# A change to a kernel

A Trainium2 kernel in raw Bass. Each change is traced through the code before it is run; then its result is given, and at the end why.

## The inputs

From the reference program:

~~~python
D_MODEL = 1024
BATCH = 1
SEQ = 256
DEPTH = 2
CTX_LEN = 256
GRID_W = 64
N_HEADS = 8
QK_NOPE = 64
QK_ROPE = 32
QK_DIM = QK_NOPE + QK_ROPE
V_DIM = 64
Q_LORA = 384
KV_LORA = 256
ROPE_BASE = 10000.0
Q_BLOCK = 128
ATTN_W = N_HEADS * V_DIM
ATTN_SCALE = QK_DIM ** -0.5
POOL_WINDOWS = (2, 4, 8, 16)
POOL_GROUPS = 4
POOL_GC = 128
POOL_W = POOL_GROUPS * POOL_GC
FFT_GROUPS = 4
FFT_GC = 128
FFT_W = FFT_GROUPS * FFT_GC
N_BRANCH = 3
OFF_Q = 0
OFF_KV = OFF_Q + Q_LORA
OFF_KR = OFF_KV + KV_LORA
OFF_POOL = OFF_KR + QK_ROPE
OFF_FFT = OFF_POOL + POOL_W
OFF_GATE = OFF_FFT + FFT_W
IN_COLS = OFF_GATE + N_BRANCH * D_MODEL
D_FF = 2816
N_EXPERTS = 8
TOP_K = 2
D_FF_EXPERT = 2816
N_DENSE = (DEPTH + 1) // 2
N_MOE = DEPTH // 2
EPS = 1e-6
kernel_name = "hybrid_mla_pool_fourier_moe_dit"
_drawn_inputs = setup_inputs
def setup_inputs(seed: int = 0) -> dict:
    key = jax.random.key(seed)
    ks = iter(jax.random.split(key, 40))
    D = D_MODEL
    def nrm(shape, scale):
        return jax.random.normal(next(ks), shape, jnp.float32) * scale
    def gain(shape):
        return 1.0 + nrm(shape, 0.02)
    return {
        'x': nrm((BATCH, SEQ, D), 1.0),
        'c': nrm((BATCH, D), 1.0),
        'ctx': nrm((BATCH, CTX_LEN, D), 1.0),
        'c_ctx': nrm((D,), 1.0),
        'w_mod': nrm((DEPTH, D, 6 * D), 0.5 * D ** -0.5),
        'b_mod': nrm((DEPTH, 6 * D), 0.02),
        'g_norm1': gain((DEPTH, D)),
        'w_in': nrm((DEPTH, D, IN_COLS), D ** -0.5),
        'b_gate': nrm((DEPTH, N_BRANCH * D), 0.02),
        'g_q': gain((DEPTH, Q_LORA)),
        'w_uq': nrm((DEPTH, Q_LORA, N_HEADS, QK_DIM), Q_LORA ** -0.5),
        'g_kv': gain((DEPTH, KV_LORA)),
        'w_ukv': nrm((DEPTH, KV_LORA, N_HEADS, QK_NOPE + V_DIM), KV_LORA ** -0.5),
        'w_pool': nrm((DEPTH, POOL_GROUPS, POOL_GC, POOL_GC), POOL_GC ** -0.5),
        's_pool': 1.0 + nrm((DEPTH, POOL_W), 0.1),
        'w_oa': nrm((DEPTH, ATTN_W, D), ATTN_W ** -0.5),
        'w_ob': nrm((DEPTH, POOL_W, D), POOL_W ** -0.5),
        'w_oc': nrm((DEPTH, FFT_W, D), FFT_W ** -0.5),
        'w_out': nrm((DEPTH, D, D), D ** -0.5),
        'g_norm2': gain((DEPTH, D)),
        'ffn_w1': nrm((N_DENSE, D, D_FF), D ** -0.5),
        'ffn_w3': nrm((N_DENSE, D, D_FF), D ** -0.5),
        'ffn_w2': nrm((N_DENSE, D_FF, D), D_FF ** -0.5),
        'moe_router': nrm((N_MOE, D, N_EXPERTS), D ** -0.5),
        'moe_bias': nrm((N_MOE, N_EXPERTS), 0.01),
        'moe_w1': nrm((N_MOE, N_EXPERTS, D, D_FF_EXPERT), D ** -0.5),
        'moe_w3': nrm((N_MOE, N_EXPERTS, D, D_FF_EXPERT), D ** -0.5),
        'moe_w2': nrm((N_MOE, N_EXPERTS, D_FF_EXPERT, D), D_FF_EXPERT ** -0.5),
        'g_final': gain((D,)),
    }
def setup_inputs(seed=0):
    import zlib
    import numpy as np
    out = dict(_drawn_inputs(seed))
    spreads = {}
    factors = {'ctx': 3.38,
     'g_norm1': 5.706,
     'b_gate': 8.0,
     'g_q': 8.0,
     'g_kv': 8.0,
     'g_norm2': 3.626,
     'moe_bias': 3.604,
     'g_final': 2.732}
    for name, (base, spread) in spreads.items():
        noise = np.random.default_rng([zlib.crc32(name.encode()), seed]).standard_normal(out[name].shape)
        drawn = base * np.exp(spread * noise) if base else spread * noise
        out[name] = __import__('jax').numpy.asarray(drawn.astype(out[name].dtype))
    for name, factor in factors.items():
        out[name] = (out[name] * factor).astype(out[name].dtype)
    return out
~~~

## The kernel

This version passes the check below. Parts that the changes do not touch are left out, as marked.

~~~python
import concourse.bass as bass
from concourse import mybir
from concourse.alu_op_type import AluOpType as ALU
ACT = mybir.ActivationFunctionType
F32 = mybir.dt.float32
F32R = mybir.dt.float32r
I32 = mybir.dt.int32
U32 = mybir.dt.uint32
AX = mybir.AxisListType.X
P = 128
D = 1024
KD = D // P
SEQ = 256
T = 2 * SEQ
DEPTH = 2
HEADS = 8
NOPE = 64
# ... lines 18 to 23 left out
KKV = KV_LORA // P
# ... lines 25 to 33 left out
EXPERTS = 8
EPS = 1e-6
MODS = 6 * KD
SPLIT_BLOCKS = 16
DIRECT_BLOCKS = 8
STAGE = 14
# ... lines 40 to 42 left out
TOK = 32
# ... lines 44 to 50 left out
HALF = SEQ // 2
# ... lines 52 to 55 left out
UP_FIRST = 12
DOWN = [list(range(UP_FIRST)), list(range(UP_FIRST, NF))]
USLOTS = UP_FIRST
PAIR = 2
SLOTS = 96
# ... lines 61 to 66 stand in the diff
BLOCKS = [hw // TOK for hw in HWS]
STARTS = [QUADS * sum(HWS[:c]) for c in range(CHUNKS)]
assert QUADS * sum(HWS) == FF
DOWNS = [[(0, b) for b in range(8)], [(1, b) for b in range(6)], [(1, 6)] + [(2, b) for b in range(7)]]
assert sum(DOWNS, []) == [(c, b) for c in range(CHUNKS) for b in range(BLOCKS[c])]
UNITS = CHUNKS * KD + sum(BLOCKS) // 2
MOE_UNITS = EXPERTS * UNITS
# ... lines 74 to 76 left out
    at = UNITS * x - len(DOWNS[-1]) // 2 if x else 0
# ... lines 78 to 84 left out
LAST_DOWN = MOE_UNITS - len(DOWNS[-1]) // 2
def unit_columns(w):
    x = (w + len(DOWNS[-1]) // 2) // UNITS
    for at, kind, c in expert_steps(x):
# ... lines 89 to 100 left out
                tiles += [(("down", half, j), len(ks)) for j in range(KD)]
# ... lines 102 to 105 left out
        self.first, self.step, at, ends = {}, {}, 0, set()
# ... lines 107 to 115 left out
        self.blocks = at
        self.units = at // SPLIT_BLOCKS
# ... lines 118 to 129 left out
EARLY_MODS = 2 * KD
# ... lines 131 to 138 left out
MOD_TILES = [(0, j) for j in range(EARLY_MODS, MODS)] + [(1, j) for j in range(MODS)]
# ... lines 140 to 170 left out
    "t_full": _ITEMS, "pT": _ITEMS, "pv": _ITEMS, "br_a": 2 * HEADS,
    "gate": KD * BRANCHES, "o_full": KD * BRANCHES, "o_used": KD * BRANCHES, "y_add": 2 * KD,
    "y_hi": KD, "y_lo": KD, "x_mix": KD,
}
_CHUNKS = EXPERTS * CHUNKS
# ... lines 176 to 183 stand in the diff
    out, seen = [], set()
    def add(item):
        if item not in seen:
            seen.add(item)
            out.append(item)
# ... lines 189 to 211 left out
                    tile("down", half, j)
    assert len(out) == walk.units + len(direct_at)
    return out
def build(nc, A):
# ... lines 216 to 220 left out
    class Region:
        def __init__(self, at):
            self.at = at
        def line(self):
            self.at = -(-self.at // LINE) * LINE
        def take(self, name, shape, dtype=F32):
            size = 4
            for n in shape[1:]:
                size *= n
            if size >= LINE:
                self.line()
            t = nc.alloc_sbuf_tensor_at(name, shape, dtype, offset=self.at)
            self.at = -(-(self.at + size) // 32) * 32
            assert self.at <= end, (name, self.at - end)
            return t
    fixed = Region(base)
    xT = fixed.take("xT", [P, KD, T])
    y_rows = Region(base).take("y_rows", [P, KD, T], F32R)
    ones = fixed.take("ones", [P, P])
    ident = fixed.take("ident", [P, P])
    iota = fixed.take("iota", [P, P])
    before = fixed.take("before", [P, P])
# ... lines 243 to 245 left out
    mod = fixed.take("mod", [P, DEPTH, 2, MODS])
    b_mod = fixed.take("b_mod", [P, DEPTH, MODS])
    gains = fixed.take("gains", [P, 2 * DEPTH + 1, KD])
    coef = fixed.take("coef", [P, 2 * DEPTH, 2, KD])
# ... lines 250 to 287 left out
    dense.at = tables_at + 18 * LINE
# ... lines 289 to 317 left out
    nr = Region(free)
# ... lines 319 to 341 left out
    ff = Region(free)
    u_hi = ff.take("u_hi", [P, USLOTS, T], F32R)
    u_lo = ff.take("u_lo", [P, USLOTS, T], F32R)
    ft = ff.take("ft", [P, 2, T])
    fu = ff.take("fu", [P, 2, T])
    ex = Region(phase)
    estage = ex.take("estage", [P, STAGE, 4 * 512])
# ... lines 349 to 355 stand in the diff
    rt_top = htok.take("rt_top", [P, 2, 8])
    rt_index = htok.take("rt_index", [P, 2, 8], U32)
    rt_indexf = htok.take("rt_indexf", [P, 2, 8])
    rt_one = htok.take("rt_one", [P, 2, 2, EXPERTS])
    rt_w = htok.take("rt_w", [P, 2, 5])
    comb = htok.take("comb", [P, 2, 2 * EXPERTS])
    mask = htok.take("mask", [P, 2, EXPERTS])
# ... lines 363 to 374 stand in the diff
        "in": Region(br_at + 2 * KB * T * 4).take("junk_in", [P, D]),
        "gate": Region(rt_at).take("junk_gate", [P, D]),
        "upu": Region(dw_at).take("junk_ffn", [P, D]),
    }
    junk["out"], junk["down"] = junk["gate"], junk["upu"]
    ps = [nc.alloc_psum_tensor(f"ps{b}", [P, 512], F32) for b in range(8)]
# ... lines 381 to 384 left out
    def S(name):
        if name not in sems:
            sems[name] = nc.alloc_semaphore(name)
        return sems[name]
# ... lines 389 to 418 left out
    def earlier(name, layer):
        return FIRST_LAYER[name] if layer else 0
    def passed(name, p):
        return FIRST_PASS[name] * p
    def pool_bank(g):
# ... lines 424 to 435 stand in the diff
        return [t for t, _ in norms if t != "n2_1"].index(tag)
    def shared(tag, k):
        return k % 2 == 1 and tag in ("n1_0", "n2_0", "n1_1")
    def scaled(tag, k):
# ... lines 440 to 491 left out
        for at, (kind, n) in enumerate(load_order(walk, direct_at)):
# ... lines 493 to 520 left out
        for name, count, k in (("out_d", 2, 2), ("out_a", 2, 0), ("out_d", 4, 6), ("out_a", 4, 4)):
# ... lines 522 to 525 left out
    def _(act):
# ... lines 527 to 553 left out
        def norm(tag, first):
# ... lines 555 to 557 left out
            if tag == "fin":
                for n, k in enumerate((0, 1, 4, 5)):
                    act.wait_ge(S("fin_nt"), n // 2 + 1)
                    act.activation(o_fin[:, k, :], nt[:, n // 2, n % 2 * SEQ:n % 2 * SEQ + SEQ], ACT.Copy,
                                   scale=gains[:, 2 * DEPTH, k:k + 1]).then_inc(S("out_a"), 1)
# ... lines 563 to 601 left out
        for layer in range(DEPTH):
# ... lines 603 to 613 left out
            for j, name in enumerate(TILES):
# ... lines 615 to 634 left out
                if name == "q2":
                    for i in range(KKV + KQ):
# ... lines 637 to 641 left out
                        rows = pkv[:, i, :] if i < KKV else pq[:, i - KKV, s0:T]
# ... lines 643 to 648 left out
            def pooled(g):
                act.wait_ge(S("pool_full"), earlier("pool_full", layer) + g + 1)
                act.activation(br[:, 1, g, lc:T], pool_bank(g)[:, 0:T - lc], ACT.Copy,
                               scale=s_pool[:, layer, g:g + 1]).then_inc(S("br_b"), 1)
# ... lines 653 to 678 left out
            def exps(n):
# ... lines 680 to 683 left out
                act.activation(prob[:, n % 2, 0:keys], ps[2 + n % 2][:, 0:keys], ACT.Exp, scale=SCALE,
                               bias=stat[:, 1, n % 4:n % 4 + 1], accum_out=stat[:, 2, n % 4:n % 4 + 1])\
# ... lines 686 to 692 left out
            def gate_tanh(m):
# ... lines 694 to 700 left out
                act.activation(gate[:, 0:T - lc], ps[0][:, 0:T - lc], ACT.Tanh, scale=0.5,
                               bias=half_b[:, layer, b * KD + j:b * KD + j + 1]).then_inc(S("gate"), 1)
# ... lines 703 to 720 left out
            def merged_hi(j):
                act.wait_ge(S("y_add"), earlier("y_add", layer) + KD + j + 1)
                act.activation(ym_hi[:, j, lc:T], yacc[:, j, lc:T], ACT.Copy, scale=0.5).then_inc(S("y_hi"), 1)
# ... lines 724 to 737 left out
            if layer == 0:
                def hidden_hi(i):
                    act.wait_ge(S("fu"), i + 1)
                    if i >= USLOTS:
                        act.wait_ge(S("walked"), walk.tile("down", 0, KD - 1))
                    act.activation(u_hi[:, i % USLOTS, :], fu[:, i % 2, :], ACT.Copy).then_inc(S("u_hi"), 1)
                for half, ks in enumerate(DOWN):
# ... lines 745 to 754 left out
                    for j in range(KD):
                        split_hi(walk.units_up_to("down", half, j) + 1)
                        if half == 1:
                            square("n1_1", 0, j)
        for n in range(4):
            act.wait_ge(S("ht_full"), n + 1)
            act.wait_ge(S("norm_rstd"), nth("n2_1") + 1)
            act.activation(htok_hi[:, n % 2, n // 2 * 512:n // 2 * 512 + 512], ps[n][:, :], ACT.Copy, scale=rstd[:, n % 2:n % 2 + 1])\
# ... lines 763 to 791 stand in the diff
            def silu(c_, v0, x, c, upto):
                cc = x * CHUNKS + c
                act.wait_ge(used, passed("e_used", p) + v0 * STAGE + (STAGE + upto))
                for t in range(TILES_E):
                    act.activation(et[:, cc % 2, t * HWS[c]:(t + 1) * HWS[c]], up_bank(x, c, t)[:, 0:HWS[c]], ACT.Silu).then_inc(S("et"), 1)
            def expert(e, v0, c_, x):
                for w, kind, c in expert_steps(x):
                    if kind == "up":
                        silu(c_, v0, x, c, w + KD)
# ... lines 801 to 837 stand in the diff
            act.activation(y_rows[0:SLOTS, 2:4, 0:SEQ], y_d[0:SLOTS, :].rearrange("p (a c) -> p a c", a=2), ACT.Copy, scale=slot).then_inc(S(f"{tag}_hi"), 1)
        most_r = []
        experts(0)
        with act.If(most_r[0] > SLOTS):
# ... lines 842 to 849 left out
    def _(dve):
# ... lines 851 to 858 left out
        def inverse_root(tag, first):
            n = T - first
            dve.wait_ge(S("norm_ss"), summed(tag))
            dve.tensor_scalar(var[:, 0:n // P], bank(tag)[:, 0:n // P], 1.0 / D, EPS, ALU.mult, ALU.add).then_inc(S("norm_var"), 1)
# ... lines 863 to 870 left out
        def add_square(tag, first, k):
# ... lines 872 to 876 left out
            dve.tensor_tensor(sq[:, 0, 0:n], sq[:, 0, 0:n], sq[:, square_slot(tag, k), 0:n], ALU.add).then_inc(S("norm_add"), 1)
        def norm(tag, first):
# ... lines 879 to 882 left out
            if tag == "fin":
                for g in range(2):
                    dve.tensor_tensor(nt[:, g, :].rearrange("p (a t) -> p a t", a=2), xT[:, 4 * g:4 * g + 2, SEQ:T],
                                      bank(tag)[:, 0:SEQ].unsqueeze(1).to_broadcast([P, 2, SEQ]), ALU.mult).then_inc(S("fin_nt"), 1)
# ... lines 887 to 929 left out
        def early_mods(half):
            dve.wait_ge(S("mod_turned"), 2 * half + 2)
            cols = slice(GT * half, GT * half + GT)
            rows = ps[7][:, 0:2 * EARLY_MODS].rearrange("p (i j s) -> p i j s", s=2, i=2)
            bias = b_mod[:, 0, 0:EARLY_MODS].rearrange("p (i j) -> p i j", i=2)
# ... lines 935 to 952 left out
        def mod_units(*key):
            for _ in range(mod_plan().get(key, 0)):
                u = unit[0]
                dve.wait_ge(S(f"mod_in{u % 2}"), 16 * (u // 2 + 1))
                rows = gw[:, u % 2, :]
# ... lines 958 to 983 left out
        for layer in range(DEPTH):
# ... lines 985 to 1149 left out
                    dve.sem_inc(S("e_used"), FREED[0])
# ... lines 1151 to 1157 left out
                    dve.sem_inc(S("e_used"), FREED[1])
# ... lines 1159 to 1174 left out
                    dve.sem_inc(S("e_used"), FREED[2])
# ... lines 1176 to 1179 left out
            if layer == 0:
                for half, ks in enumerate(DOWN):
# ... lines 1182 to 1195 left out
                    for j in range(KD):
# ... lines 1197 to 1199 left out
                        dve.wait_ge(S("walked"), walk.tile("down", half, j))
# ... lines 1201 to 1218 left out
        def token_low(n):
            dve.wait_ge(S("htok_hi"), n + 1)
            dve.scalar_tensor_tensor(htok_lo[:, n % 2, n // 2 * 512:n // 2 * 512 + 512], ps[n][:, :], rstd[:, n % 2:n % 2 + 1],
                                     htok_hi[:, n % 2, n // 2 * 512:n // 2 * 512 + 512], ALU.mult, ALU.subtract).then_inc(S("htok_lo"), 1)
# ... lines 1223 to 1233 left out
        dve.tensor_tensor(mask[:, :, :], rt_one[:, :, 0, :], rt_one[:, :, 1, :], ALU.add).then_inc(S("mask"), 1)
# ... lines 1235 to 1248 left out
        def combine():
            dve.wait_ge(S("rt_exp"), 1)
            step(dve.memset(comb[:, :, :], 0.0))
            for t in range(2):
# ... lines 1253 to 1255 left out
                step(dve.tensor_scalar(comb[:, t, 0:EXPERTS], rt_one[:, t, 0, :], rt_w[:, t, 3:4], None, ALU.mult))
                step(dve.scalar_tensor_tensor(comb[:, t, 0:EXPERTS], rt_one[:, t, 1, :], rt_w[:, t, 4:5], comb[:, t, 0:EXPERTS], ALU.mult, ALU.add))
        def part_rows(done, count):
            for n, (b, q) in enumerate(((3, 3), (4, 0), (4, 3))):
                dve.tensor_copy(y_d[n * TOK:(n + 1) * TOK, :], ps[b][q * TOK:(q + 1) * TOK, :]).then_inc(done, 1)
            for n in (1, 2):
                rows = slice(n * TOK, (n + 1) * TOK)
# ... lines 1263 to 1279 stand in the diff
                                         y_rows[0:SLOTS, 0:2, 0:SEQ], ALU.mult, ALU.subtract).then_inc(S("y_lo_e"), 1)
                dve.wait_ge(S("y_hi_e"), at)
                dve.scalar_tensor_tensor(y_rows[0:SLOTS, 6:8, 0:SEQ], y_d[0:SLOTS, :].rearrange("p (a c) -> p a c", a=2), slot,
                                         y_rows[0:SLOTS, 2:4, 0:SEQ], ALU.mult, ALU.subtract).then_inc(S("y_lo_e"), 1)
            def add_rows(e, x, k4):
                dve.wait_ge(S("sc_full"), passed("sc_full", p) + e * 4 + (4 * x + k4 + 1))
                for i in range(2):
                    kk = 2 * k4 + i
                    dve.scalar_tensor_tensor(xT[:, kk, SEQ:T], ps[5 + k4 % 3][:, i * SEQ:(i + 1) * SEQ],
                                             mod[:, 1, 1, 5 * KD + kk:5 * KD + kk + 1], xT[:, kk, SEQ:T],
                                             ALU.mult, ALU.add).then_inc(S("x_add"), 1)
            def gated(c_, x, c):
                cc, n = x * CHUNKS + c, HWS[c]
                for t in range(TILES_E):
                    dve.wait_ge(S("et"), passed("et", p) + c_ * TILES_E + (TILES_E * cc + t + 1))
                    cols = slice(t * n, (t + 1) * n)
                    dve.tensor_tensor(eu[:, cc % 2, cols], et[:, cc % 2, cols], up_bank(x, c, t)[:, n:2 * n], ALU.mult).then_inc(S("eu"), 1)
                dve.wait_ge(S("eu"), passed("eu", p) + c_ * TILES_E + TILES_E * (cc + 1))
                dve.transpose(ehT[:, c, 0:TILES_E * n], eu[:, cc % 2, 0:TILES_E * n]).then_inc(S("ehT"), 1)
            def expert(e, v0, c_, x):
                for w, kind, c in expert_steps(x):
                    if kind == "up":
                        if c == 1 and x >= 1:
                            for k4 in range(3):
                                add_rows(e, x, k4)
                        gated(c_, x, c)
# ... lines 1306 to 1320 stand in the diff
                most_of_all()
            if p == 0:
# ... lines 1323 to 1346 stand in the diff
        def last_adds(tag, n):
            for k4 in range(KD // 2):
                dve.wait_ge(S(f"{tag}_sc"), 4 * n + k4 + 1)
                for i in range(2):
                    kk = 2 * k4 + i
                    dve.scalar_tensor_tensor(xT[:, kk, SEQ:T], ps[(5, 6, 7, 1)[k4]][:, i * SEQ:(i + 1) * SEQ],
                                             mod[:, 1, 1, 5 * KD + kk:5 * KD + kk + 1], xT[:, kk, SEQ:T],
                                             ALU.mult, ALU.add).then_inc(S(f"{tag}_add"), 1)
# ... lines 1355 to 1365 left out
    def _(pool):
# ... lines 1367 to 1372 left out
        for layer in range(DEPTH):
# ... lines 1374 to 1384 left out
            for g in range(GROUPS):
# ... lines 1386 to 1392 left out
                rows = pool_in[:, g, s0:2, :]
# ... lines 1394 to 1413 left out
    def _(pe):
        at = [0]
# ... lines 1416 to 1481 left out
        for layer in range(DEPTH):
# ... lines 1483 to 1641 left out
            def branch(m):
                b = MERGE[m][1]
                slot = direct_unit(("proj", layer, m // 2))
# ... lines 1645 to 1683 left out
            def token_rows(k):
                if k == 0:
                    pe.wait_ge(S("first_coef"), 6)
                for t in range(2):
                    rows = xT[:, k, SEQ + t * P:SEQ + (t + 1) * P]
# ... lines 1689 to 1692 left out
                for t in range(2):
                    rows = xT[:, k, SEQ + t * P:SEQ + (t + 1) * P]
# ... lines 1695 to 1755 left out
        keep_clock(5, CLOCK_ROUTE[1])
        def experts(p):
            used = S("e_used")
            if p >= 1:
# ... lines 1760 to 1806 stand in the diff
                return estage[:, LANDING[w % STAGE], :]
            def up(v0, w, x, c, kk):
# ... lines 1809 to 1815 stand in the diff
                at = (t * BLOCKS[c] + b) * TOK
                return ehT[:, c, at:at + TOK]
            def down(v0, w, d):
                for u in range(len(DOWNS[d]) // 2):
                    rows = landed(v0, w + u)
                    two = DOWNS[d][2 * u:2 * u + 2]
                    first, last = (d, u) == (0, 0), d == CHUNKS - 1 and u == len(DOWNS[d]) // 2 - 1
                    for i, (c, b) in enumerate(two):
                        for q in range(QUADS):
                            t, f = (q, 0) if q < TILES_E else (0, 1)
                            pe.matmul(ps[3][q * TOK:(q + 1) * TOK, :], turned(c, b, t), rows[:, i * D + f * 512:i * D + f * 512 + 512],
                                      start=(first and i == 0), stop=(last and i == 1))
                    for q in range(QUADS):
# ... lines 1829 to 1839 stand in the diff
                    for i in range(2):
# ... lines 1841 to 1848 stand in the diff
                    if kind == "up":
# ... lines 1850 to 1867 stand in the diff
                                pe.wait_ge(S("y_lo_e"), passed("y_lo_e", p) + e * 2 + 2 * x)
                            elif p >= 1:
# ... lines 1870 to 1903 stand in the diff
            ins = sum_squares("fin", SEQ, k, k == 0, k == KD - 1)
            if k == KD - 1:
                ins.then_inc(S("norm_ss"), 1)
        most_r = []
        experts(0)
        with pe.If(most_r[0] > SLOTS):
# ... lines 1910 to 1952 left out
def layout(i):
# ... lines 1954 to 1969 left out
        at = {"kv": off_kv, "q": 0, "fft": off_fft, "pool": off_pool}[name[:-1]] + g * P
        return w[:, at:at + P]
    split = []
    for key, _ in split_stream():
# ... lines 1974 to 1982 left out
        elif kind in ("upg", "upu"):
            w = i["ffn_w1" if kind == "upg" else "ffn_w3"][0]
            b = _blocks(w[:, key[1] * P:(key[1] + 1) * P])
        else:
            ks = DOWN[key[1]]
# ... lines 1988 to 1995 left out
    for key in direct_stream():
# ... lines 1997 to 2003 left out
        elif kind == "head":
            for x in range(2):
                h = 2 * key[2] + x
                q = i["w_uq"][layer][:, h, :]
                turned = q[:, NOPE:][:, partner]
# ... lines 2009 to 2020 left out
    turned = [i["w_mod"][layer][:, j * P:(j + 1) * P].T for layer, j in MOD_TILES]
    both = np.stack([i["moe_w1"][0], i["moe_w3"][0]], axis=0).reshape(2, EXPERTS, KD, P, FF)
    moe = np.zeros((MOE_UNITS, P, 2 * D), np.float32)
    for x in range(EXPERTS):
        downs = [(at, d) for at, kind, d in expert_steps(x) if kind == "down" and d < CHUNKS - 1]
        downs.append((UNITS * (x + 1) + KD - len(DOWNS[-1]) // 2 if x + 1 < EXPERTS else LAST_DOWN, CHUNKS - 1))
        for at, kind, c in expert_steps(x):
# ... lines 2028 to 2031 left out
        for at, d in downs:
# ... lines 2033 to 2059 left out
~~~

## The check

Each version is built for the chip and then run in the instruction-level simulator with its race detector on. The run must end, and the outputs must be finite and agree with the reference within bounds. A version can fail by a data race, a semaphore race, a deadlock, NaN or inf, wrong values, a read of memory that it has not written, or a refusal by the build. The simulator fills memory that was never written with NaN and refuses most reads of bytes that still belong to an earlier tile. The race detector takes semaphore waits and drains, with what follows from them, as order. Queue order serves between TensorE's matmuls and transposes, except in the row-tile case below; on another engine it does not order a compute instruction's write after an earlier compute instruction's read, whatever the distance. It also counts as data races, when nothing orders them, two engines on one PSUM bank and 32-partition quadrant, reads included; two matmuls from different row tiles of one tiling mode into one bank and quadrant; and two Pool instructions in which different Q7 cores both read or both write the same 16 partitions, the cores being counted from each operand's start partition. A wait on an engine's compute instruction covers its earlier compute instructions. Most reads of SBUF or PSUM bytes last written under another tensor's name are refused, padding included.

## Change 1, to the kernel above

~~~diff
--- before.py
+++ after.py
@@ -61,6 +61,8 @@
 PASSES = -(-SEQ // SLOTS)
 LINE = 512
 TILES_E = SLOTS // TOK
+BATCH = 4
+BATCHES = EXPERTS // BATCH
 QUADS = P // TOK
 HWS = (256, 224, 224)
 CHUNKS = len(HWS)
@@ -176,8 +178,8 @@
 FIRST_PASS = {
     "e_in": 16 * MOE_UNITS // STAGE, "e_used": MOE_UNITS,
     "et": _CHUNKS * TILES_E, "eu": _CHUNKS * TILES_E, "ehT": _CHUNKS,
-    "sel": 2 * EXPERTS, "ga_full": 2 * (EXPERTS - 1), "xrow": 2 * (EXPERTS - 1), "gt_full": 2 * EXPERTS, "xg": 2 * EXPERTS,
-    "st_full": EXPERTS, "selT": EXPERTS, "w_slot": EXPERTS,
+    "sel": 2 * BATCHES, "gt_full": KD * BATCHES, "xg": KD * BATCHES,
+    "st_full": 3 * BATCHES, "selT": 2 * BATCHES, "w_slot": BATCHES,
     "y_hi_e": 2 * (EXPERTS - 1), "y_lo_e": 2 * (EXPERTS - 1), "y_d": 5 * (EXPERTS - 1), "sc_full": 4 * (EXPERTS - 1), "x_add": KD * (EXPERTS - 1),
 }
 def load_order(walk, direct_at):
@@ -349,7 +351,7 @@
     et = ex.take("et", [P, 2, TILES_E * HWS[0]])
     eu = ex.take("eu", [P, 2, TILES_E * HWS[0]])
     ehT = ex.take("ehT", [P, CHUNKS, TILES_E * HWS[0]])
-    htok = Region(max(ex.at, nr.at))
+    htok = Region(ex.at)
     htok_hi = htok.take("htok_hi", [P, 2, D], F32R)
     htok_lo = htok.take("htok_lo", [P, 2, D], F32R)
     rt_logit = htok.take("rt_logit", [P, 2, EXPERTS])
@@ -363,12 +365,11 @@
     posm = htok.take("posm", [P, PASSES, 2, 2 * EXPERTS])
     most = htok.take("most", [P, 1])
     most_i = htok.take("most_i", [P, 1], I32)
-    sel = htok.take("sel", [P, 2, 2, SLOTS], F32R)
-    selT = htok.take("selT", [P, 2, SEQ], F32R)
-    xg = htok.take("xg", [P, 2, KD, SLOTS])
+    sel = htok.take("sel", [P, 2, BATCH * SLOTS], F32R)
+    selT = htok.take("selT", [P, EXPERTS, SEQ], F32R)
+    xg = htok.take("xg", [P, BATCH, KD, SLOTS])
     y_d = htok.take("y_d", [P, 512])
-    w_slot = htok.take("w_slot", [P, 2])
-    xrow = htok.take("xrow", [P, D])
+    w_slot = htok.take("w_slot", [P, EXPERTS])
     nr.line()
     o_fin = nc.alloc_sbuf_tensor_at("o_fin", [P, KD, SEQ], F32, offset=nr.at)
     junk = {
@@ -424,12 +425,12 @@
         return ps[(4, 5, 2, 3)[g]]
     def up_bank(x, c, t):
         return ps[(5 if (x, c) == (0, 1) else 0) + t]
+    def gather_bank(k):
+        return ps[5 + k % 3]
     def last_used(p):
         return passed("e_used", p) + STAGE + MOE_UNITS
     def bank(tag):
         return ps[0 if tag == "fin" else 6]
-    def one_of(t, e, n):
-        return t[:, n:n + 1] if isinstance(e, int) else t[:, bass.ds(e + n, 1)]
     def nth(tag):
         return [t for t, _ in norms].index(tag)
     def spread(tag):
@@ -763,29 +764,25 @@
                 .then_inc(S("htok_hi"), 1)
         def experts(p):
             used = S("e_used")
-            def gathered_rows(e, x):
-                for f in range(2):
-                    act.wait_ge(S("ga_full"), passed("ga_full", p) + e * 2 + (2 * x + f - 1))
-                    act.activation(xrow[0:SLOTS, f * 512:f * 512 + 512], ps[6 + f][0:SLOTS, :], ACT.Copy).then_inc(S("xrow"), 1)
-            def gathered(e, x):
-                for f in range(2):
-                    act.wait_ge(S("gt_full"), passed("gt_full", p) + e * 2 + (2 * x + f + 1))
-                    for i in range(4):
-                        k = 4 * f + i
-                        ins = act.activation(xg[:, x % 2, k, :], ps[5 + f][:, i * SLOTS:(i + 1) * SLOTS], ACT.Identity,
-                                             bias=mod[:, 1, 1, 3 * KD + k:3 * KD + k + 1], scale=coef[:, 3, 1, k:k + 1])
-                    ins.then_inc(S("xg"), 1)
-            def turned_select(e, x, b):
-                act.wait_ge(S("st_full"), passed("st_full", p) + e + (x + 1))
-                act.activation(selT[0:SLOTS, x % 2, :], ps[b][0:SLOTS, 0:SEQ], ACT.Copy).then_inc(S("selT"), 1)
-                act.activation(w_slot[0:SLOTS, x % 2:x % 2 + 1], ps[b][0:SLOTS, SEQ:SEQ + 1], ACT.Copy).then_inc(S("w_slot"), 1)
+            def gathered(b):
+                for k in range(KD):
+                    act.wait_ge(S("gt_full"), passed("gt_full", p) + KD * b + k + 1)
+                    act.activation(xg[:, :, k, :], gather_bank(k)[:, 0:BATCH * SLOTS].rearrange("p (e s) -> p e s", s=SLOTS), ACT.Identity,
+                                   bias=mod[:, 1, 1, 3 * KD + k:3 * KD + k + 1], scale=coef[:, 3, 1, k:k + 1]).then_inc(S("xg"), 1)
+            def turned_selects(b):
+                for q in range(2):
+                    act.wait_ge(S("st_full"), passed("st_full", p) + 3 * b + q + 1)
+                    x = BATCH * b + 2 * q
+                    act.activation(selT[0:SLOTS, x:x + 2, :], ps[5 + q][0:SLOTS, :].rearrange("p (e t) -> p e t", t=SEQ), ACT.Copy).then_inc(S("selT"), 1)
+                act.wait_ge(S("st_full"), passed("st_full", p) + 3 * b + 3)
+                act.activation(w_slot[0:SLOTS, BATCH * b:BATCH * b + BATCH], ps[7][0:SLOTS, 0:BATCH], ACT.Copy).then_inc(S("w_slot"), 1)
             def rows_hi(e, x, v0, upto):
                 act.wait_ge(used, passed("e_used", p) + v0 * STAGE + (STAGE + upto))
-                act.wait_ge(S("w_slot"), passed("w_slot", p) + e + x)
+                act.wait_ge(S("w_slot"), passed("w_slot", p) + (x - 1) // BATCH + 1)
                 act.wait_ge(S("sc_full"), passed("sc_full", p) + e * 4 + 4 * x)
                 if p >= 1:
                     act.wait_ge(S("fx_sc"), 4 * p)
-                slot = w_slot[0:SLOTS, (x - 1) % 2:(x - 1) % 2 + 1]
+                slot = w_slot[0:SLOTS, x - 1:x]
                 act.activation(y_rows[0:SLOTS, 0:2, 0:SEQ], ps[3][0:SLOTS, :].rearrange("p (a c) -> p a c", a=2), ACT.Copy, scale=slot).then_inc(S("y_hi_e"), 1)
                 act.wait_ge(S("y_d"), passed("y_d", p) + e * 5 + 5 * x)
                 act.activation(y_rows[0:SLOTS, 2:4, 0:SEQ], y_d[0:SLOTS, :].rearrange("p (a c) -> p a c", a=2), ACT.Copy, scale=slot).then_inc(S("y_hi_e"), 1)
@@ -801,37 +798,30 @@
                         if p == 0 and (x, c) == (0, 0):
                             act.wait_ge(S("rt_diff"), 1)
                             act.activation(rt_w[:, :, 1], rt_w[:, :, 0], ACT.Exp).then_inc(S("rt_exp"), 1)
-                        if c == 1:
-                            if x == 0:
-                                turned_select(e, x, 5)
-                            if x + 1 < EXPERTS:
-                                gathered_rows(e, x + 1)
-                        if c == 2 and x + 1 < EXPERTS:
-                            gathered(e, x + 1)
-                            turned_select(e, x + 1, 7)
+                        if (x, c) == (0, 1):
+                            turned_selects(0)
+                        if (x, c) == (BATCH - 1, CHUNKS - 1):
+                            gathered(1)
                     elif c == CHUNKS - 1:
                         rows_hi(e, x, v0, w + len(DOWNS[c]) // 2)
-            gathered(0, 0)
+                    elif (x, c) == (BATCH - 1, 1):
+                        turned_selects(1)
+            gathered(0)
             if p == 0:
                 act.wait_ge(S("most_ready"), 1)
                 most_r.append(act.value_load(most_i[0:1, 0:1], min_val=0, max_val=SEQ))
             expert(0, 0, 0, 0)
-            if p == 0:
-                for x in range(1, EXPERTS - 1):
-                    expert(0, 0, 0, x)
-            else:
-                with act.Fori(0, EXPERTS // PAIR - 1) as e2:
-                    for x in (1, 2):
-                        expert(e2 * PAIR, e2 * (PAIR * UNITS // STAGE), e2 * (PAIR * CHUNKS), x)
+            for x in range(1, EXPERTS - 1):
+                expert(0, 0, 0, x)
             expert(0, 0, 0, EXPERTS - 1)
             act.activation(warm[:, p:p + 1], ones[:, 0:1], ACT.Sqrt)
-            act.wait_ge(S("w_slot"), passed("w_slot", p) + EXPERTS)
+            act.wait_ge(S("w_slot"), passed("w_slot", p) + BATCHES)
             act.wait_ge(S("sc_full"), passed("sc_full", p) + 4 * EXPERTS)
             if p >= 1:
                 act.wait_ge(used, last_used(p))
         def last_rows_hi(p, tag, n):
             act.wait_ge(S("e_used"), last_used(p - 1))
-            slot = w_slot[0:SLOTS, (EXPERTS - 1) % 2:(EXPERTS - 1) % 2 + 1]
+            slot = w_slot[0:SLOTS, EXPERTS - 1:EXPERTS]
             act.activation(y_rows[0:SLOTS, 0:2, 0:SEQ], ps[3][0:SLOTS, :].rearrange("p (a c) -> p a c", a=2), ACT.Copy, scale=slot)\
                 .then_inc(S(f"{tag}_hi"), 1)
             act.wait_ge(S(f"{tag}_yd"), 5 * n + 5)
@@ -1263,17 +1253,31 @@
                 dve.wait_ge(done, count + n + 1)
                 dve.tensor_tensor(y_d[rows, :], y_d[rows, :], ps[4][rows, :], ALU.add).then_inc(done, 1)
             dve.wait_ge(done, count + 5)
+        def last_part_rows(p, done, count):
+            def copied(n, b, q):
+                dve.tensor_copy(y_d[n * TOK:(n + 1) * TOK, :], ps[b][q * TOK:(q + 1) * TOK, :]).then_inc(done, 1)
+            dve.wait_ge(S("y_upper"), p)
+            copied(1, 4, 0)
+            copied(2, 4, 3)
+            for n in (1, 2):
+                rows = slice(n * TOK, (n + 1) * TOK)
+                dve.wait_ge(done, count + n)
+                dve.tensor_tensor(y_d[rows, :], y_d[rows, :], ps[4][rows, :], ALU.add).then_inc(done, 1)
+            dve.wait_ge(S("e_used"), last_used(p - 1))
+            copied(0, 3, 3)
         def experts(p):
-            def select(e, x):
-                if x >= 2 or p:
-                    dve.wait_ge(S("st_full"), passed("st_full", p) + e + x - 1)
+            def select(b):
+                if b or p:
+                    dve.wait_ge(S("st_full"), passed("st_full", p) + 3 * b)
                 for t in range(2):
-                    dve.tensor_scalar(sel[:, x % 2, t, :], iota[:, 0:SLOTS], one_of(posm[:, p, t, :], e, x), None, ALU.is_equal).then_inc(S("sel"), 1)
+                    at = posm[:, p, t, BATCH * b:BATCH * b + BATCH]
+                    dve.tensor_tensor(sel[:, t, :].rearrange("p (e s) -> p e s", s=SLOTS), iota[:, 0:SLOTS].unsqueeze(1).to_broadcast([P, BATCH, SLOTS]),
+                                      at.unsqueeze(2).to_broadcast([P, BATCH, SLOTS]), ALU.is_equal).then_inc(S("sel"), 1)
             def rows_lo(e, x, used_by):
                 dve.wait_ge(S("e_used"), used_by)
                 part_rows(S("y_d"), passed("y_d", p) + e * 5 + 5 * (x - 1))
-                slot = w_slot[0:SLOTS, (x - 1) % 2:(x - 1) % 2 + 1]
-                dve.wait_ge(S("w_slot"), passed("w_slot", p) + e + x)
+                slot = w_slot[0:SLOTS, x - 1:x]
+                dve.wait_ge(S("w_slot"), passed("w_slot", p) + (x - 1) // BATCH + 1)
                 at = passed("y_hi_e", p) + e * 2 + 2 * x
                 dve.wait_ge(S("y_hi_e"), at - 1)
                 dve.scalar_tensor_tensor(y_rows[0:SLOTS, 4:6, 0:SEQ], ps[3][0:SLOTS, :].rearrange("p (a c) -> p a c", a=2), slot,
@@ -1306,15 +1310,13 @@
                         if p == 0 and (x, c) == (0, 0):
                             combine()
                             dve.sem_inc(S("comb"), 1)
-                        if c == 0 and x == 0:
-                            select(e, x + 1)
                         if c == 1 and x >= 1:
                             add_rows(e, x, 3)
                     elif c == CHUNKS - 1:
                         rows_lo(e, x, passed("e_used", p) + v0 * STAGE + (STAGE + w + len(DOWNS[c]) // 2))
-                        if x + 1 < EXPERTS:
-                            select(e, x + 1)
-            select(0, 0)
+                        if x == 1:
+                            select(1)
+            select(0)
             if p == 0:
                 for n in range(1, 4):
                     token_low(n)
@@ -1323,24 +1325,19 @@
                 dve.wait_ge(S("most_ready"), 1)
                 most_r.append(dve.value_load(most_i[0:1, 0:1], min_val=0, max_val=SEQ))
             expert(0, 0, 0, 0)
-            if p == 0:
-                for x in range(1, EXPERTS - 1):
-                    expert(0, 0, 0, x)
-            else:
-                with dve.Fori(0, EXPERTS // PAIR - 1) as e2:
-                    for x in (1, 2):
-                        expert(e2 * PAIR, e2 * (PAIR * UNITS // STAGE), e2 * (PAIR * CHUNKS), x)
+            for x in range(1, EXPERTS - 1):
+                expert(0, 0, 0, x)
             expert(0, 0, 0, EXPERTS - 1)
-            dve.wait_ge(S("w_slot"), passed("w_slot", p) + EXPERTS)
+            dve.wait_ge(S("w_slot"), passed("w_slot", p) + BATCHES)
             if p >= 1:
                 dve.wait_ge(S("e_used"), last_used(p))
         def last_rows_lo(p, tag, n):
-            slot = w_slot[0:SLOTS, (EXPERTS - 1) % 2:(EXPERTS - 1) % 2 + 1]
-            dve.wait_ge(S("e_used"), last_used(p - 1))
-            part_rows(S(f"{tag}_yd"), 5 * n)
+            slot = w_slot[0:SLOTS, EXPERTS - 1:EXPERTS]
+            last_part_rows(p, S(f"{tag}_yd"), 5 * n)
             dve.wait_ge(S(f"{tag}_hi"), 2 * n + 1)
             dve.scalar_tensor_tensor(y_rows[0:SLOTS, 4:6, 0:SEQ], ps[3][0:SLOTS, :].rearrange("p (a c) -> p a c", a=2), slot,
                                      y_rows[0:SLOTS, 0:2, 0:SEQ], ALU.mult, ALU.subtract).then_inc(S(f"{tag}_lo"), 1)
+            dve.wait_ge(S(f"{tag}_yd"), 5 * n + 5)
             dve.wait_ge(S(f"{tag}_hi"), 2 * n + 2)
             dve.scalar_tensor_tensor(y_rows[0:SLOTS, 6:8, 0:SEQ], y_d[0:SLOTS, :].rearrange("p (a c) -> p a c", a=2), slot,
                                      y_rows[0:SLOTS, 2:4, 0:SEQ], ALU.mult, ALU.subtract).then_inc(S(f"{tag}_lo"), 1)
@@ -1760,47 +1757,40 @@
                 pe.wait_ge(S("fx_add"), KD * p)
             else:
                 pe.sem_inc(S("sc_full"), 4)
-            def first_gather():
-                pe.wait_ge(S("sel"), passed("sel", p) + 2)
-                for f in range(2):
+            def gather(b):
+                pe.wait_ge(S("sel"), passed("sel", p) + 2 * (b + 1))
+                if b:
+                    pe.wait_ge(S("x_add"), passed("x_add", p) + KD * (BATCH - 1))
+                for first in range(0, KD, 3):
+                    ks = range(first, min(first + 3, KD))
                     for n, rows in enumerate((htok_hi, htok_lo)):
-                        if p == 0:
-                            pe.wait_ge(S(("htok_hi", "htok_lo")[n]), 2 * (f + 1))
-                        for k in range(4):
+                        for k in ks:
+                            if n == 0 and k >= 3:
+                                pe.wait_ge(S("xg"), passed("xg", p) + KD * b + k - 2)
                             for t in range(2):
-                                ins = pe.matmul(ps[5 + f][:, k * SLOTS:(k + 1) * SLOTS], rows[:, t, (4 * f + k) * P:(4 * f + k + 1) * P], sel[:, 0, t, :],
-                                                start=(n == 0 and k == 0 and t == 0), stop=(n == 1 and k == 3 and t == 1))
-                    ins.then_inc(S("gt_full"), 1)
-            def gather_rows(e, x):
-                pe.wait_ge(S("sel"), passed("sel", p) + e * 2 + 2 * (x + 1))
-                if x >= 2:
-                    pe.wait_ge(S("x_add"), passed("x_add", p) + e * KD + (KD * (x - 2) + 6))
-                else:
-                    pe.wait_ge(S("eu"), passed("eu", p) + 2 * TILES_E)
-                for f in range(2):
-                    for t in range(2):
-                        for n, rows in enumerate((htok_hi, htok_lo)):
-                            ins = pe.matmul(ps[6 + f][0:SLOTS, :], sel[:, x % 2, t, :], rows[:, t, f * 512:f * 512 + 512],
-                                            start=(t == 0 and n == 0), stop=(t == 1 and n == 1))
-                    ins.then_inc(S("ga_full"), 1)
-            def gather_turn(e, x):
-                pe.wait_ge(S("xrow"), passed("xrow", p) + e * 2 + 2 * x)
-                pe.wait_ge(S("x_add"), passed("x_add", p) + e * KD + KD * (x - 1))
-                pe.wait_ge(S("selT"), passed("selT", p) + e + x)
-                pe.wait_ge(S("w_slot"), passed("w_slot", p) + e + x)
-                for f in range(2):
-                    for k in range(4):
-                        ins = pe.transpose(ps[5 + f][:, k * SLOTS:(k + 1) * SLOTS], xrow[0:SLOTS, (4 * f + k) * P:(4 * f + k + 1) * P], ident[0:SLOTS, 0:SLOTS])
-                    ins.then_inc(S("gt_full"), 1)
-            def turned_select(e, x, b):
-                if x == 0:
+                                if p == 0 and b == 0:
+                                    pe.wait_ge(S(("htok_hi", "htok_lo")[n]), 2 * (k // 4) + t + 1)
+                                ins = pe.matmul(gather_bank(k)[:, 0:BATCH * SLOTS], rows[:, t, k * P:(k + 1) * P], sel[:, t, :],
+                                                start=(n == 0 and t == 0), stop=(n == 1 and t == 1))
+                            if n == 1:
+                                ins.then_inc(S("gt_full"), 1)
+            def turned_selects(b):
+                if b == 0:
                     if p == 0:
                         pe.wait_ge(S("comb"), 1)
                     pe.wait_ge(S("eu"), passed("eu", p) + 2 * TILES_E)
-                for t in range(2):
-                    pe.transpose(ps[b][0:SLOTS, t * P:(t + 1) * P], sel[:, x % 2, t, :].bitcast(F32), ident[:, :])
-                for t in range(2):
-                    ins = pe.matmul(ps[b][0:SLOTS, SEQ:SEQ + 1], sel[:, x % 2, t, :].bitcast(F32), one_of(comb[:, t, :], e, x), start=(t == 0), stop=(t == 1))
+                pe.wait_ge(S("xg"), passed("xg", p) + KD * (b + 1))
+                for q in range(2):
+                    for i in range(2):
+                        at = (2 * q + i) * SLOTS
+                        for t in range(2):
+                            ins = pe.transpose(ps[5 + q][0:SLOTS, i * SEQ + t * P:i * SEQ + (t + 1) * P], sel[:, t, at:at + SLOTS].bitcast(F32), ident[:, :])
+                    ins.then_inc(S("st_full"), 1)
+                for i in range(BATCH):
+                    x = BATCH * b + i
+                    for t in range(2):
+                        ins = pe.matmul(ps[7][0:SLOTS, i:i + 1], sel[:, t, i * SLOTS:(i + 1) * SLOTS].bitcast(F32), comb[:, t, x:x + 1],
+                                        start=(t == 0), stop=(t == 1))
                 ins.then_inc(S("st_full"), 1)
             def landed(v0, w):
                 pe.wait_ge(S(f"e_in{w % STAGE}"), passed("e_in", p) + v0 * 16 + 16 * (w // STAGE + 1))
@@ -1809,7 +1799,7 @@
                 rows, n = landed(v0, w), 2 * HWS[c]
                 for t in range(TILES_E):
                     for q in range(QUADS):
-                        ins = pe.matmul(up_bank(x, c, t)[q * TOK:(q + 1) * TOK, 0:n], xg[:, x % 2, kk, t * TOK:(t + 1) * TOK],
+                        ins = pe.matmul(up_bank(x, c, t)[q * TOK:(q + 1) * TOK, 0:n], xg[:, x % BATCH, kk, t * TOK:(t + 1) * TOK],
                                         rows[:, q * n:(q + 1) * n], start=(kk == 0), stop=(kk == KD - 1))
                 ins.then_inc(used, 1)
             def turned(c, b, t):
@@ -1829,11 +1819,29 @@
                         t, i = 1 + q // 2, q % 2
                         ins = pe.matmul(ps[4][q * TOK:(q + 1) * TOK, :], turned(*two[i], t), rows[:, i * D + 512:i * D + D], start=first, stop=last)
                     ins.then_inc(used, 1)
+            def last_down(d):
+                units = len(DOWNS[d]) // 2
+                blocks = [DOWNS[d][2 * u:2 * u + 2] for u in range(units)]
+                for u in range(units):
+                    rows = landed(0, LAST_DOWN + u)
+                    for q in range(QUADS):
+                        t, i = 1 + q // 2, q % 2
+                        ins = pe.matmul(ps[4][q * TOK:(q + 1) * TOK, :], turned(*blocks[u][i], t), rows[:, i * D + 512:i * D + D],
+                                        start=False, stop=(u == units - 1))
+                ins.then_inc(S("y_upper"), 1)
+                for u in range(units):
+                    rows = landed(0, LAST_DOWN + u)
+                    for i, (c, b) in enumerate(blocks[u]):
+                        for q in range(QUADS):
+                            t, f = (q, 0) if q < TILES_E else (0, 1)
+                            ins = pe.matmul(ps[3][q * TOK:(q + 1) * TOK, :], turned(c, b, t), rows[:, i * D + f * 512:i * D + f * 512 + 512],
+                                            start=False, stop=(u == units - 1 and i == 1))
+                    ins.then_inc(used, 1)
             def scatter(e, x, fills):
                 if 0 in fills:
                     pe.wait_ge(S("y_lo_e"), passed("y_lo_e", p) + e * 2 + 2 * x)
-                    pe.wait_ge(S("selT"), passed("selT", p) + e + (x + 1))
-                    pe.wait_ge(S("w_slot"), passed("w_slot", p) + e + (x + 1))
+                    pe.wait_ge(S("selT"), passed("selT", p) + 2 * (x // BATCH + 1))
+                    pe.wait_ge(S("w_slot"), passed("w_slot", p) + x // BATCH + 1)
                 else:
                     pe.wait_ge(S("x_add"), passed("x_add", p) + e * KD + (KD * (x - 1) + 2))
                 for k4 in fills:
@@ -1841,8 +1849,8 @@
                         kk = 2 * k4 + i
                         o = ps[5 + k4 % 3][:, i * SEQ:(i + 1) * SEQ]
                         at = kk % 2 * P
-                        pe.matmul(o, y_rows[0:SLOTS, kk // 2, at:at + P], selT[0:SLOTS, (x - 1) % 2, :], start=True, stop=False)
-                        ins = pe.matmul(o, y_rows[0:SLOTS, 4 + kk // 2, at:at + P], selT[0:SLOTS, (x - 1) % 2, :], start=False, stop=True)
+                        pe.matmul(o, y_rows[0:SLOTS, kk // 2, at:at + P], selT[0:SLOTS, x - 1, :], start=True, stop=False)
+                        ins = pe.matmul(o, y_rows[0:SLOTS, 4 + kk // 2, at:at + P], selT[0:SLOTS, x - 1, :], start=False, stop=True)
                     ins.then_inc(S("sc_full"), 1)
             def expert(e, v0, c_, x):
                 for w, kind, c in expert_steps(x):
@@ -1850,18 +1858,15 @@
                         if (x, c) not in ((0, 0), (0, 1)):
                             pe.wait_ge(S("eu"), passed("eu", p) + c_ * TILES_E + TILES_E * (x * CHUNKS + c))
                         for kk in range(KD):
-                            if c == 0 and kk % 4 == 0:
-                                pe.wait_ge(S("xg"), passed("xg", p) + e * 2 + 2 * x + kk // 4 + 1)
+                            if c == 0 and x % BATCH == 0:
+                                pe.wait_ge(S("xg"), passed("xg", p) + KD * (x // BATCH) + kk + 1)
                             if c == 1 and kk == KD // 2 and x >= 1:
                                 scatter(e, x, (0, 1, 2))
                             up(v0, w + kk, x, c, kk)
                         if c == 1 and x >= 1:
                             scatter(e, x, (3,))
-                            if x + 1 < EXPERTS:
-                                gather_rows(e, x + 1)
-                        if c == 2 and x + 1 < EXPERTS:
-                            gather_turn(e, x + 1)
-                            turned_select(e, x + 1, 7)
+                        if (x, c) == (BATCH - 1, CHUNKS - 1):
+                            gather(1)
                     else:
                         if c == 0:
                             if x >= 1:
@@ -1870,34 +1875,29 @@
                                 pe.wait_ge(S("fx_lo"), 2 * p)
                         pe.wait_ge(S("ehT"), passed("ehT", p) + c_ + (x * CHUNKS + c + 1 - (CHUNKS if c == CHUNKS - 1 else 0)))
                         down(v0, w, c)
-                        if (x, c) == (0, 0):
-                            turned_select(e, x, 5)
-                            gather_rows(e, x + 1)
-            first_gather()
+                        if (x, c) in ((0, 0), (BATCH - 1, 1)):
+                            turned_selects(x // (BATCH - 1))
+            gather(0)
             if p == 0:
                 pe.wait_ge(S("most_ready"), 1)
                 most_r.append(pe.value_load(most_i[0:1, 0:1], min_val=0, max_val=SEQ))
             expert(0, 0, 0, 0)
-            if p == 0:
-                for x in range(1, EXPERTS - 1):
-                    expert(0, 0, 0, x)
-            else:
-                with pe.Fori(0, EXPERTS // PAIR - 1) as e2:
-                    for x in (1, 2):
-                        expert(e2 * PAIR, e2 * (PAIR * UNITS // STAGE), e2 * (PAIR * CHUNKS), x)
+            for x in range(1, EXPERTS - 1):
+                expert(0, 0, 0, x)
             expert(0, 0, 0, EXPERTS - 1)
             pe.wait_ge(S("ehT"), passed("ehT", p) + EXPERTS * CHUNKS)
-            down(0, LAST_DOWN, CHUNKS - 1)
-            pe.wait_ge(S("selT"), passed("selT", p) + EXPERTS)
+            last_down(CHUNKS - 1)
+            pe.wait_ge(S("selT"), passed("selT", p) + 2 * BATCHES)
         def last_scatter(tag, n):
-            pe.wait_ge(S(f"{tag}_lo"), 2 * n + 2)
             for k4 in range(KD // 2):
+                if k4 % 2 == 0:
+                    pe.wait_ge(S(f"{tag}_lo"), 2 * n + k4 // 2 + 1)
                 for i in range(2):
                     kk = 2 * k4 + i
                     o = ps[(5, 6, 7, 1)[k4]][:, i * SEQ:(i + 1) * SEQ]
                     at = kk % 2 * P
-                    pe.matmul(o, y_rows[0:SLOTS, kk // 2, at:at + P], selT[0:SLOTS, (EXPERTS - 1) % 2, :], start=True, stop=False)
-                    ins = pe.matmul(o, y_rows[0:SLOTS, 4 + kk // 2, at:at + P], selT[0:SLOTS, (EXPERTS - 1) % 2, :], start=False, stop=True)
+                    pe.matmul(o, y_rows[0:SLOTS, kk // 2, at:at + P], selT[0:SLOTS, EXPERTS - 1, :], start=True, stop=False)
+                    ins = pe.matmul(o, y_rows[0:SLOTS, 4 + kk // 2, at:at + P], selT[0:SLOTS, EXPERTS - 1, :], start=False, stop=True)
                 ins.then_inc(S(f"{tag}_sc"), 1)
         def last_squares(k):
             pe.wait_ge(S("norm_sq"), KD * nth("fin") + k + 1)
~~~

### Trace

1. Hunks in order.
- New constants: `BATCH = 4`, `BATCHES = 2`.
- `FIRST_PASS`: totals for sel, gt_full, xg, st_full, selT, w_slot. ga_full and xrow are dropped.
- `htok` now starts at `ex.at`, no longer at the max with `nr.at`.
- Shapes: sel [P,2,384], selT [P,8,256], xg [P,4,8,96], w_slot [P,8]. xrow is gone.
- `gather_bank` gives banks 5, 6, 7. `one_of` is gone.
- ACT: `gathered(b)`, `turned_selects(b)`, new slot indices, loop unrolled.
- DVE: `last_part_rows`, batched `select`, loop unrolled.
- PE: `gather`, `turned_selects`, `last_down`, scatter waits, a split wait in `last_scatter`.

2. Totals per pass. sel gets 2 per batch, 4. gt_full and xg get one per k, 16. st_full gets two from the q loop and one at the end, 3 per batch, 6. selT gets 2 per batch, 4. w_slot gets 1, 2. All equal `FIRST_PASS`. y_d and sc_full are unaltered.

3. Are the operands legal? `select` compares iota, broadcast over e, with four posm columns, broadcast over s. Both inputs are SBUF from partition 0 and the output is [P,4,96]. A gather matmul has 384 columns, 1536 bytes, inside one 2 KiB bank. `gathered` reads [P,4,96] and writes `xg[:, :, k, :]` of the same shape. The selT copy reads 512 columns into [96,2,256]. All shapes agree.

4. gather(0) accumulation. The first trip has k = 0, 1, 2 in banks 5, 6, 7: hi for all three, then lo. `start` is true only at n=0, t=0 and each group has its own bank, so no open group is cleared. At k=3, bank 5 waits xg 1, so k=0 has been read. At k=7, bank 6 waits xg 5, so k=4 has been read. In pass 0 the waits on htok_hi and htok_lo are `2 * (k // 4) + t + 1`: k=0, t=0 gives 1; k=7, t=1 gives 4. Tokens are written as n%2 = t, n//2 = half, so each read has its writer. The PE has waited htok_lo 4 before any expert writes banks 0 to 2.

5. Is bank 7 free at gather(0)? It was not written at this point before. The `sel` wait covers DVE work ahead of select(0). `most_of_all()` stands later on DVE and its operands are left out, so a bank 7 read there cannot be settled.

6. Banks at (0,1): `up_bank` gives 5, 6, 7. Expert 0 chunk 0 has waited xg 1 to 8, so the gather banks are drained. turned_selects(0) waits eu 6, so both DVE and (through et) ACT have finished those banks. ACT reads bank 5 after st_full 1 while PE writes bank 6, then 7. The four weight columns in bank 7 each finish before the next `start`, which clears bits and not data.

7. sel has one copy. select(1) follows rows_lo in expert 1 and waits st_full 3. PE matmuls complete in order (the Trainium skill's TensorE page), so both gather(0) and the turns have read it. In pass 1 select(0) waits 6. That closes.

8. gather(1) at (3,2): it waits sel 4 and x_add 24. Expert 3 brings x_add to 24 through `add_rows(e, x, 3)` in DVE's up step of chunk 1. Could that wait on the gather? ACT issues silu(3,2) before `gathered(1)`, DVE runs add_rows after gated(3,1), ahead of gated(3,2), and scatter (3,) is already on PE. No cycle. ACT overwrites xg only after gt_full 9, behind every up of experts 0 to 3 on PE, so there is no write over a live read.

9. turned_selects(1) follows down(3,1) and waits xg 16, so banks 5 to 7 are drained. ACT meets it in its own (3,1) down branch, after gathered(1). Scatter at x=4 waits selT 4 and w_slot 2 before taking those banks, and reads selT[3]. At x=1 it waits 2 and 1 and reads selT[0]; at x=7 it reads selT[6].

10. Slot weights: rows_hi at x=4 reads column 3 and waits `(x - 1) // BATCH + 1` = 1; at x=5 column 4 waits 2; at x=7 column 6 waits 2. Right. The unrolled later pass uses e = v0 = c_ = 0 with absolute x, as pass 0 does, so its offsets agree.

11. last_down: bank 4 for four units, then y_upper, then bank 3 for the same units with four `used` increments. `start=False` continues groups opened at chunk 0. Slots stay held until the second reading, so the loader cannot overwrite them, and last_used is still reached. DVE reads bank 4 while PE writes bank 3: separate banks.

12. last_part_rows: increments run copy 1, copy 2, add 1, add 2, copy 0, five in all. Waits count+1 and count+2 name the copy each add needs. Is the earlier y_d content still being read? ACT's read raised y_hi_e, which DVE waited on; DVE's read raised y_lo_e, which PE's scatter waited at 14 before y_upper. Ordered. The y_d reader waits 5n+5 on both engines. DVE's bank 3 copy takes partitions 96 to 127 while ACT reads 0 to 95: different quadrants.

13. last_scatter: k4 0 and 1 read y_rows 0, 1, 4, 5 after lo 2n+1, which itself follows hi 2n+1. k4 2 and 3 read 2, 3, 6, 7 after 2n+2. Banks 5 and 6 were last read by DVE adds ahead of that lo.

14. Space and overlap. sel +1536, selT +6144, xg +6144, xrow -4096 make about +9.5 KiB, offset by any drop in `htok`. If `nr.at` exceeded `ex.at`, norm buffers now share bytes with htok. Overlap up to 16384 bytes lands on htok_hi and htok_lo. For n2_1 their writes follow norm_rstd and so the squares; the fin norm comes after the last gather. The danger is rstd itself, or a longer overlap reaching selT, which last_scatter reads while fin squares begin. The nr allocations and base are left out, so neither the total nor this overlap can be formed. o_fin at `nr.at` is written after the whole fin sum, behind every scatter.

15. Weighing: every printed count, bank handover and reuse closes. The remaining risks are the htok move (a race or stale-bytes refusal), bank 7 before gather(0), and the space assert, all on unseen lines. The riskiest visible access is xg being overwritten by gathered(1), closed by its gt_full wait behind the ups of (3,2); next is the early y_d write, closed by y_upper behind scatter's y_lo_e wait. The forecast is a pass, and a data race from the overlap would be the likeliest failure.

Verdict before the run: it passes the check (chance of passing: 73 in 100).

### Result

The version passed the check. It also gave the right result on a Trainium2 chip.

## Why change 1 passed

A near version failed with a data race:

~~~text
PsumBankConflict: PSUM bank conflict (core 0): PE WRITE(ps5) and the earlier Activation READ(ps5) both use PSUM bank 5, partitions 0-31, and nothing orders them: the earlier instruction is Activation instruction #553 and engine PE is only synchronized with Activation instructions through #551.
Prior Instruction I-3803 : ACT Activation wait:S[gt_full]>=15 out=[dt.float32@xg_146_set+576:[[3072, 128], [768, 4], [1, 96]]] in=[dt.float32@ps5_set:[[512, 128], [1, 384]], dt.float32@mod_58_set+174:[[192, 128], [1, 1]], dt.float32@coef_61_set+62:[[64, 128], [1, 1]], 0] func=ActivationFunctionType.Identity  update:S[xg]++1
[cut]
~~~

From that version to this one:

~~~diff
--- before.py
+++ after.py
@@ -1780,4 +1780,5 @@
                         pe.wait_ge(S("comb"), 1)
                     pe.wait_ge(S("eu"), passed("eu", p) + 2 * TILES_E)
+                pe.wait_ge(S("xg"), passed("xg", p) + KD * (b + 1))
                 for q in range(2):
                     for i in range(2):
~~~

The easiest place to break is the handover from `gather(1)` to `turned_selects(1)`. `gather_bank(k)` is `ps[5 + k % 3]`, so k = 5, 6, 7 use banks 7, 5, 6. Inside the gather, PE's only waits on `xg` are for `KD * b + k - 2`. With b = 1 the last such wait, at k = 7, is xg 13, which covers the ACT reads up to k = 4. The reads of k = 5, 6 and 7 are still open when `turned_selects(1)` writes `ps[5 + q]` and `ps[7]`.

The near version's message names this pair. The ACT read waits `gt_full` 15 = 8 + 6 + 1, so k = 6, and its output offset 576 = 6 * 96 agrees; it reads ps5. PE is synchronized through #551, which by count is k = 4, while the read is #553. The added line, `pe.wait_ge(S("xg"), passed("xg", p) + KD * (b + 1))`, waits for 16 in pass 0 and covers all three reads. For b = 0, the wait before kk = 7 of expert 0 chunk 0 already reached xg 8.

The rule, from the message and the PSUM skill page: a PE write and an ACT read on one bank and quadrant must be ordered.

The trace in hindsight. The forecast was right. Step 9 decided it: "so banks 5 to 7 are drained" after the wait for xg 16 is exactly what the near version lacked, though the step did not say that the gather's own waits stop at 13. Step 6 gave the b = 0 counterpart correctly. Step 5 (bank 7 before `gather(0)`) and step 14 (space, `htok` against the norm buffers) rested on left-out lines; the pass settles both for the checker, as no race, stale read or space refusal arose. The chip run gave the right result but does not by itself prove each ordering.

To carry over. When a gather rotates through a few PSUM banks with waits that lag its index, count which evacuations the last inner wait covers. The next writer of those banks needs a wait for the remaining ones.
